# A change to a kernel

A Trainium2 kernel in Tile for eight cores. Each change is traced through the code before it is run; then its result is given, and at the end why.

## The inputs

From the reference program:

~~~python
D_MODEL = 2048
BATCH = 1
SEQ = 256
DEPTH = 2
N_A_LAYERS = max(1, DEPTH // 2)
N_B_LAYERS = DEPTH - N_A_LAYERS
S5_GROUP_CH = 16
S5_GROUPS = D_MODEL // S5_GROUP_CH
S5_STATE = 64
HEAD_DIM = 128
N_HEADS = D_MODEL // HEAD_DIM
N_KV_HEADS = 4
DILATED_PATTERNS = ((128, 1), (512, 4), (2048, 16))
N_GROUPS = len(DILATED_PATTERNS)
FFN_HIDDEN = ((8 * D_MODEL // 3 + 255) // 256) * 256
EPS = 1e-6
NEG_INF = -1e30
kernel_name = "yoco_s5_dilated_attention_hybrid"
_drawn_inputs = setup_float32
def setup_float32(seed: int = 0) -> dict:
    key = jax.random.key(0)
    ks = jax.random.split(key, 24)
    f32 = jnp.float32
    def nrm(k, shape, scale):
        return jax.random.normal(k, shape, f32) * scale
    na, nbl, D, F = N_A_LAYERS, N_B_LAYERS, D_MODEL, FFN_HIDDEN
    G, P, C = S5_GROUPS, S5_STATE, S5_GROUP_CH
    x = nrm(ks[0], (BATCH, SEQ, D), 1.0)
    n_idx = jnp.arange(P, dtype=f32)
    s5_lam_re = -0.5 + nrm(ks[1], (na, G, P), 0.01)
    s5_lam_im = math.pi * n_idx + nrm(ks[2], (na, G, P), 0.01)
    s5_log_dt = jax.random.uniform(ks[3], (na, G), f32, math.log(1e-3), math.log(1e-1))
    s5_b_re = nrm(ks[4], (na, G, P, C), (2 * C) ** -0.5)
    s5_b_im = nrm(ks[5], (na, G, P, C), (2 * C) ** -0.5)
    s5_c_re = nrm(ks[6], (na, G, C, P), (2 * P) ** -0.5)
    s5_c_im = nrm(ks[7], (na, G, C, P), (2 * P) ** -0.5)
    s5_d = nrm(ks[8], (na, D), 1.0)
    s5_w_glu = nrm(ks[9], (na, D, 2 * D), D ** -0.5)
    a_norm_mix = 1.0 + nrm(ks[10], (na, D), 0.02)
    ffn_norm = 1.0 + nrm(ks[11], (DEPTH, D), 0.02)
    ffn_w_in = nrm(ks[12], (DEPTH, D, 2 * F), D ** -0.5)
    ffn_w_out = nrm(ks[13], (DEPTH, F, D), F ** -0.5)
    b_norm_mix = 1.0 + nrm(ks[14], (nbl, D), 0.02)
    attn_w_q = nrm(ks[15], (nbl, D, N_GROUPS * N_HEADS * HEAD_DIM), D ** -0.5)
    attn_w_o = nrm(ks[16], (nbl, N_HEADS * HEAD_DIM, D), (N_HEADS * HEAD_DIM) ** -0.5)
    kv_norm = 1.0 + nrm(ks[17], (D,), 0.02)
    w_kv = nrm(ks[18], (D, 2 * N_KV_HEADS * HEAD_DIM), D ** -0.5)
    final_norm = 1.0 + nrm(ks[19], (D,), 0.02)
    return {"x": x, "s5_lam_re": s5_lam_re, "s5_lam_im": s5_lam_im, "s5_log_dt": s5_log_dt,
            "s5_b_re": s5_b_re, "s5_b_im": s5_b_im, "s5_c_re": s5_c_re, "s5_c_im": s5_c_im,
            "s5_d": s5_d, "s5_w_glu": s5_w_glu, "a_norm_mix": a_norm_mix,
            "ffn_norm": ffn_norm, "ffn_w_in": ffn_w_in, "ffn_w_out": ffn_w_out,
            "b_norm_mix": b_norm_mix, "attn_w_q": attn_w_q, "attn_w_o": attn_w_o,
            "kv_norm": kv_norm, "w_kv": w_kv, "final_norm": final_norm}
def setup_float32(seed=0):
    import zlib
    import numpy as np
    out = dict(_drawn_inputs(seed))
    spreads = {}
    factors = {'s5_lam_re': 8.0,
     's5_b_re': 3.469,
     's5_b_im': 3.482,
     's5_c_re': 3.502,
     's5_c_im': 3.472,
     'a_norm_mix': 6.004,
     'ffn_norm': 2.867,
     'b_norm_mix': 8.0,
     'kv_norm': 8.0,
     'final_norm': 2.913}
    for name, (base, spread) in spreads.items():
        noise = np.random.default_rng([zlib.crc32(name.encode()), seed]).standard_normal(out[name].shape)
        drawn = base * np.exp(spread * noise) if base else spread * noise
        out[name] = jnp.asarray(drawn.astype(out[name].dtype))
    for name, factor in factors.items():
        out[name] = (out[name] * factor).astype(out[name].dtype)
    return out
def setup_inputs():
    return {k: jnp.asarray(v).astype(jnp.bfloat16) for k, v in setup_float32(0).items()}
~~~

## The kernel

This version passes the check below. Parts that the changes do not touch are left out, as marked.

~~~python
import math
import ml_dtypes
import numpy as np
from concourse import mybir
import concourse.bass as bass
F16 = mybir.dt.float16
F32 = mybir.dt.float32
BF = mybir.dt.bfloat16
U16 = mybir.dt.uint16
ACT = mybir.ActivationFunctionType
OP = mybir.AluOpType
AX = mybir.AxisListType
C3 = ("core_a", "core_b", "hbm")
GROUPS = [list(range(8))]
EPS = 1e-6
HID = 704
# ... lines 17 to 25 stand in the diff
        "s5_b_re": (None, C3, None, None), "s5_b_im": (None, C3, None, None),
        "s5_c_re": (None, C3, None, None), "s5_c_im": (None, C3, None, None),
        "s5_d": (None, C3), "a_norm_mix": (None, C3), "ffn_norm": (None, C3),
        "final_norm": (C3,),
        "ffn_w_out": (None, C3, None), "attn_w_o": (None, None, C3),
    }
def _consts():
    p = np.arange(128)
    c16 = np.zeros((128, 400), np.float16)
    c16[:, :128] = np.eye(128)
    c16[(p + 64) % 128, 128 + p] = 1.0
    c16[:, 256:272] = (p[:, None] % 16 == np.arange(16)[None])
    c16[:, 272:400] = (p[:, None] // 16 == p[None] // 16)
    c32 = np.zeros((128, NC32), np.float32)
    c32[:, 0] = np.where(p < 64, 1.0, -1.0)
    c32[:, 1] = -0.5
    c32[:, 2] = -c32[:, 0]
    c32[:, 3] = math.pi / 2
    c32[:, 4:36] = np.arange(1, 33)[None]
    c32[:, 36:45] = np.arange(9)[None]
    c32[:, 45:54] = np.arange(9)[None] / TWO_PI
    c32[:, 54] = c32[:, 0] * TURN
# ... lines 48 to 53 stand in the diff
    for qb, kb in ((0, 0), (1, 0), (1, 1)):
        d = (128 * qb + p)[:, None] - (128 * kb + p)[None]
        for ok in ((d >= 0) & (d <= 128), (d >= 0) & (d % 4 == 0), (d >= 0) & (d % 16 == 0)):
            out.append(np.where(ok, 0.0, -1e30))
# ... lines 58 to 70 stand in the diff
        sb = es.enter_context(tc.sbuf_pool(name="sb", bufs=1))
        wk = es.enter_context(tc.sbuf_pool(name="wk", bufs=2))
        s5es = ExitStack()
        s5p = s5es.enter_context(tc.sbuf_pool(name="s5p", bufs=1))
        ps = es.enter_context(tc.psum_pool(name="ps", bufs=1))
        def mm(name, shape=(128, 512), dt=F32):
            return ps.tile(list(shape), dt, name=name, tag="mm", bufs=7)
# ... lines 78 to 116 stand in the diff
        xr = sb.tile([128, 2, 256], BF, name="xr")
        cb = sb.tile([128, 1152], BF, name="cb")
        gL = sb.tile([128, 256], BF, name="gL")
        colv = lambda ap: ap.rearrange("(k p) -> p k", p=128)
        with nc.allow_non_contiguous_dma(reason="per-partition vectors"):
            SP.dma_start(out=dsk[:], in_=colv(ins["s5_d"][0]))
        MASK = [cb[:, 0:384], cb[:, 384:1152]]
        wq_insts = []
        gate = [None, 0]
        SYNC = mybir.DependencyInfo(mybir.DependencyClass.Sync, mybir.DependencyReason.DATA)
        def wdma(out, in_, depth=3):
            d = SP.dma_start(out=out, in_=in_)
            if gate[1]:
                tc.add_manual_dep(d.ins, gate[0].ins.name, SYNC, reason="exchange first")
                gate[1] -= 1
            if len(wq_insts) >= depth:
                tc.add_manual_dep(d.ins, wq_insts[-depth].ins.name, SYNC, reason="few weight loads in flight")
            wq_insts.append(d)
        def bcast(h, ev, msg):
            with tc.collective(replica_groups=GROUPS, stream=f"half{h}", shared_outs=[ev[:]], sems=1) as cc:
                inc = cc.remote_dma_broadcast_einops(ev[:].bitcast(U16), msg.bitcast(U16), remote_sem=cc.sems[0], repeat="R p f -> S p R f")
                cc.wait_inc(cc.sems[0], inc, acquire=[ev[:]])
        def a2a(h, ev, msg):
            with tc.collective(replica_groups=GROUPS, stream=f"half{h}", shared_outs=[ev[:]], sems=1) as cc:
                inc = cc.remote_dma_broadcast_einops(ev[:], msg, remote_sem=cc.sems[0], rearrange="R p S f -> S p R f")
                cc.wait_inc(cc.sems[0], inc, acquire=[ev[:]])
        small = lambda name, n=1, dt=F32: wk.tile([128, n], dt, name=name, bufs=4)
        def rsqrt_mean(out, ss, n):
            t = wk.tile([128, n], F32, name="rst", bufs=4)
            V.tensor_scalar(t[:], ss, 1.0 / 2048, EPS, OP.mult, OP.add)
            P.tensor_tensor(out, t[:], MHALF.broadcast_to([128, n]), OP.pow)
        def exchange(parts):
            with tc.collective(replica_groups=GROUPS, shared_outs=[ev[:] for ev, _, _ in parts], sems=len(parts)) as cc:
                incs = []
                for i, (ev, msg, a) in enumerate(parts):
                    if a:
                        incs.append(cc.remote_dma_broadcast_einops(ev[:], msg, remote_sem=cc.sems[i], rearrange="R p S f -> S p R f"))
                    else:
                        incs.append(cc.remote_dma_broadcast_einops(ev[:].bitcast(U16), msg.bitcast(U16), remote_sem=cc.sems[i], repeat="R p f -> S p R f"))
                for i, (ev, _, _) in enumerate(parts):
                    cc.wait_inc(cc.sems[i], incs[i], acquire=[ev[:]])
        ET = mybir.EngineType
        stile = lambda shape, dt, name, **kw: s5p.tile(list(shape), dt, name=name, **kw)
        bc = lambda ap, ax, shape: ap.unsqueeze(ax).broadcast_to(list(shape))
        u32 = lambda ap: ap.bitcast(mybir.dt.uint32)
        def f32v(gt, name):
            o = sb.tile(list(gt.shape), F32, name=name)
            V.tensor_copy(o[:], gt[:])
            return o
        wm_ps = mm("wm_ps")
        def warm(n):
            for _ in range(n):
                T.matmul(wm_ps[:, 0:128], lhsT=I16, rhs=I16, start=True, stop=True)
        with tc.manual_schedule(engines={ET.PE, ET.Activation, ET.DVE, ET.Pool}):
            Bz = stile([128, 2, 1152], F16, "Bz")
            V.memset(Bz[:].bitcast(F32), 0.0)
            St = stile([128, 16, 33], F16, "St")
            V.memset(St[:, :, 0], 0.0)
            m8 = stile([128, 16, 32], F32, "m8")
            V.memset(m8[:, :, 0], 0.0)
            l_ps = tr("l_ps", (128, 2, 16), BF)
            for a in range(2):
                T.transpose(l_ps[:, a, :], lam[:, 2 * a:2 * a + 2, :].rearrange("g a p -> g (a p)"), IB[0:16, 0:16])
            dt_ = stile([128, 16], F32, "dt_")
            S.activation(dt_[:], ldt[:], ACT.Exp)
            LR = stile([128, 2, 16], F32, "LR")
# ... lines 183 to 198 stand in the diff
            ssl = stile([128, 1], F32, "ssl")
            junk = stile([128, 512], BF, "junk")
            gate[:] = [V.scalar_tensor_tensor(junk[:], xs[:], 1.0, xs[:], OP.mult, OP.mult, accum_out=ssl[:]), 3]
            wglu = sb.tile([128, 16, 512], BF, name="wglu")
            wg_v = ins["s5_w_glu"][0].rearrange("(k p) c -> p k c", p=128)
            for q in range(4):
                for v in range(2):
                    wdma(wglu[:, 4 * q:4 * q + 4, 256 * v:256 * v + 256],
                         wg_v[:, 4 * q:4 * q + 4, bass.ds(pid * 256 + 2048 * v, 256)])
            wdma(xr[:], ins["x"][0].rearrange("(h p) c -> p h c", h=2)[:, :, bass.ds(pid * 256, 256)])
            win = [None, None]
            def load_in(l, lo=0, hi=16):
                if lo == 0:
                    win[l] = sb.tile([128, 16, 2 * HID], BF, name=f"win{l}", tag="win")
                v = ins["ffn_w_in"][l].rearrange("(k p) c -> p k c", p=128)
                n = 1 if l else 2
                for q in range(lo, hi, n):
                    m = min(q + n, hi)
                    for u in range(2):
                        wdma(win[l][:, q:m, HID * u:HID * u + HID],
                             v[:, q:m, bass.ds(pid * HID + 5632 * u, HID)], depth=4 if l else 3)
            small_loads = [(gQ[0:16, :], ins["b_norm_mix"][0].rearrange("(k p) -> k p", p=128)),
                           (gQ[16:32, :], ins["kv_norm"][:].rearrange("(k p) -> k p", p=128))]
            small_loads += [(gF[:, l], colv(ins["ffn_norm"][l])) for l in range(2)]
            with nc.allow_non_contiguous_dma(reason="per-partition vectors"):
                for o, i in small_loads:
                    tc.add_manual_dep(SP.dma_start(out=o, in_=i).ins, wq_insts[-1].ins.name, SYNC, reason="not needed early")
            load_in(0, 0, 8)
# ... lines 227 to 241 stand in the diff
            warm(6)
            c_ps = tr("c_ps", (128, 2, 2, 128), BF)
            for w in range(2):
                for hf in range(2):
                    T.transpose(c_ps[:, w, hf, :], cn[:, hf, w:w + 2, :].rearrange("q a p -> q (a p)"), IB)
            bX = stile([128, 2, 16, 16], F16, "bX")
            cT = stile([128, 2, 16, 16], F16, "cT")
            S.copy(bX[:, 0].rearrange("p c g -> p g c"), bn[:])
# ... lines 250 to 267 stand in the diff
            V.tensor_tensor(ft[:, 2], ft[:, 2], LR[:, 1], OP.mult)
            V.tensor_tensor(ft[:, 3], ft[:, 3], ft[:, 4], OP.add)
            V.tensor_tensor(ft[:, 2], ft[:, 5], ft[:, 2], OP.subtract)
            V.tensor_tensor(f[:, 0], ft[:, 3], ft[:, 1], OP.mult)
            V.tensor_tensor(f[:, 1], ft[:, 2], ft[:, 1], OP.mult)
            V.tensor_scalar_mul(f[:, 3], f[:, 0], NSGN)
            V.tensor_scalar_mul(f[:, 2], f[:, 1], NSGN)
            warm(24)
            ss_ps = tr("ss_ps", (128, 2, 2), F32)
            for R in range(8):
# ... lines 278 to 351 stand in the diff
            S.preload_act_table(ACT.Gelu_apprx_tanh)
            BD = stile([128, 2, 8, 128], F16, "BD")
            ksb = stile([128, 2, 128], F16, "ksb")
            def kern(hf):
                k_ps = mm("k_ps", (128, 128))
                for g in range(8):
                    for w in range(2):
                        T.matmul(k_ps[:], lhsT=Bz[:, hf, g * 128:g * 128 + 128],
                                 rhs=ct[:, w, 0:8, :, 8 * hf + g].rearrange("p k c -> p (k c)"), start=g == 0 and w == 0, stop=False)
                T.matmul(k_ps[:, 0:16], lhsT=I16, rhs=dm[:, hf], start=False, stop=True)
                S.copy(ksb[:, hf], k_ps[:])
            def blockdiag(hf):
# ... lines 364 to 372 stand in the diff
                    T.matmul(ut_ps[:, hf, s, :], lhsT=h0n[:, s, 128 * hf:128 * hf + 128], rhs=I16, start=True, stop=True)
            uT = stile([128, 2, 128, 2], F16, "uT")
            S.copy(uT[:].rearrange("p h t s -> p h s t"), ut_ps[:])
            uTv = uT[:].rearrange("p h (j q) s -> p h j (q s)", q=4)
# ... lines 377 to 390 stand in the diff
                    T.matmul(y_pss[hf][:, :, tau:8], lhsT=BD[:, hf, tau, :], rhs=uTv[:, hf, :, 0:8 - tau],
                             start=tau == 0, stop=False, skip_group_check=True)
            intra(0)
            ys_ps = mm("ys_ps", (128, 4, 128))
            for g in range(16):
                b, gq = g // 4, g % 4
# ... lines 397 to 403 stand in the diff
            g_ps = tr("g_ps", (128, 32), BF)
            T.transpose(g_ps[:], gQ[:], IB[0:32, 0:32])
            V.tensor_copy(gN[:].rearrange("p t k -> p (t k)"), g_ps[:])
            z = stile([128, 2, 2, 128], F16, "z")
            for hf in range(2):
                y_ps = y_pss[hf]
                for hi in range(2):
                    b = 2 * hf + hi
                    for i in range(8):
                        T.matmul(y_ps[64 * hi:64 * hi + 64, :, i], lhsT=ys[:, i].rearrange("p g c -> p (g c)"),
                                 rhs=I16[:, 32 * b:32 * b + 32], start=False, stop=(i == 7 and hi == 1), skip_group_check=True)
                gate[:] = [S.activation(z[:, :, hf, :], y_ps[:].rearrange("p (h a) i -> p h (a i)", h=2), ACT.Gelu_apprx_tanh), 3]
            warm(40)
        load_in(0, 8, 13)
        evz, evx, evp, evo = {}, {}, {}, {}
        def recv(tag, n):
            return (lt if tag[0] == "q" else sb).tile([128, 8, n], F16, name="ev_" + tag, tag="ev_" + tag, bufs=1)
        for h in range(2):
            evz[h] = recv(f"c{h}", 256)
        exchange([(evz[h], z[:, h].rearrange("p k t -> p (k t)"), False) for h in range(2)])
        s5es.close()
        lt = es.enter_context(tc.sbuf_pool(name="lt", bufs=1, reuse_waits="tile"))
        def load_out(l):
            w = lt.tile([128, 6, 2048], BF, name=f"wout{l}", tag="wout")
            src = ins["ffn_w_out"][l]
            for a in range(5):
# ... lines 430 to 434 left out
        wq = lt.tile([128, 16, 3, 256], BF, name="wq")
        wkv = lt.tile([128, 16, 2, 128], BF, name="wkv")
        wo = lt.tile([128, 16, 256], BF, name="wo")
        wout = [None, None]
        def load_attn():
            wq_v = ins["attn_w_q"][0].rearrange("(k p) (g c) -> p k g c", p=128, g=3)
            wkv_v = ins["w_kv"][:].rearrange("(k p) (t c) -> p k t c", p=128, t=2)
# ... lines 442 to 448 left out
        def load_o():
            wo_v = ins["attn_w_o"][0].rearrange("(k p) c -> p k c", p=128)
            for q in range(4):
                wdma(wo[:, 4 * q:4 * q + 4, :], wo_v[:, 4 * q:4 * q + 4, :], depth=4)
        def scale_kv():
            for kt in range(16):
                S.mul(wkv[:, kt].bitcast(F16), wkv[:, kt], gN[:, 1, kt:kt + 1])
# ... lines 456 to 459 left out
        def norm_post(h, gain):
# ... lines 461 to 465 left out
            for k in range(2):
                T.transpose(t_ps[:, k, :], x16[:, 128 * k:128 * k + 128], I16)
# ... lines 468 to 477 left out
        def row_scale(ev):
            ss = small("ss")
            V.tensor_reduce(ss[:], ev[:, :, 256:258].bitcast(F32).rearrange("p r o -> p (r o)"), AX.X, OP.add)
# ... lines 481 to 488 left out
        def residual(h, p, name, last=False):
            old = xcur[h]
            if not last:
                x16s[h] = wk.tile([128, 256], F16, name="x16")
                V.tensor_tensor(x16s[h][:], p, old[:], OP.add)
            def late():
                xcur[h] = wk.tile([128, 256], F32, name=name, tag="xres", bufs=6)
                V.tensor_tensor(xcur[h][:], p, old[:], OP.add)
# ... lines 497 to 499 left out
        def glu(h, mid=nop):
            p = mm("glu_ps")
            for kt in range(16):
                T.matmul(p[:], lhsT=act_half(evz[h], kt), rhs=wglu[:, kt, :], start=kt == 0, stop=kt == 15)
# ... lines 504 to 506 left out
            S.activation(th[:], p[:, 256:512], ACT.Tanh, scale=0.5)
            t = wk.tile([128, 256], F32, name="glu_t")
            V.scalar_tensor_tensor(t[:], th[:], 1.0, p[:, 0:256], OP.add, OP.mult)
            x16 = wk.tile([128, 256], F16, name="x16")
            V.scalar_tensor_tensor(x16[:], t[:], 0.5, xr[:, h], OP.mult, OP.add)
            x16s[h] = x16
            def late():
                xcur[h] = wk.tile([128, 256], F32, name="x1", tag="xres", bufs=6)
                V.scalar_tensor_tensor(xcur[h][:], t[:], 0.5, xr[:, h], OP.mult, OP.add)
            xlate[h] = late
        a16s, aTs = {}, {}
        def a_tr(h, bi):
            c0, cw_ = CHUNKS[bi]
            t_ps = tr("a_ps", (128, 2, 128), F16)
            T.transpose(t_ps[:, 0, :], a16s[h][:, c0:c0 + 128], I16)
            if cw_ == 256:
                T.transpose(t_ps[:, 1, :], a16s[h][:, c0 + 128:c0 + 256], I16)
            else:
                for i in range(2):
                    T.transpose(t_ps[64 * i:64 * i + 64, 1, :], a16s[h][:, 640:704], I16)
            V.tensor_copy(aTs[h][:, 2 * bi:2 * bi + 2, :], t_ps[:])
        def ffn_in(h, l, ev, mids, at={}, before_last=nop):
# ... lines 529 to 532 left out
            for bi, (c0, cw_) in enumerate(CHUNKS):
                if bi == 2:
                    before_last()
                p = mm("in_ps", (128, 2, cw_))
                for kt in range(16):
                    T.matmul(p[:], lhsT=act_half(ev, kt), rhs=w[:, kt, :].rearrange("p (u c) -> p u c", u=2)[:, :, c0:c0 + cw_],
# ... lines 539 to 541 left out
                    if (bi, kt) in at:
                        at[bi, kt]()
                sg = wk.tile([128, 256], F32, name="sg")
                S.activation(sg[:, 0:cw_], p[:, 0, :], ACT.Silu, scale=r[:])
                V.scalar_tensor_tensor(a16s[h][:, c0:c0 + cw_], p[:, 1, :], r[:], sg[:, 0:cw_], OP.mult, OP.mult)
                mids[bi]()
        evc = {}
        def out_k(h, l, p, kt, start, stop):
            o, cols, hi = p
            if kt < 5:
                T.matmul(o, lhsT=aTs[h][:, kt, :], rhs=cols(wout[l][:, kt, 1024 * hi:1024 * hi + 1024]), start=start, stop=stop)
            else:
                m = slice(64 * hi, 64 * hi + 64)
                T.matmul(o, lhsT=aTs[h][m, 5, :], rhs=cols(wout[l][m, 5, 0:1024]), start=start, stop=stop)
        def ffn_out(h, l, mids, first=nop, inner=nop):
            pm = wk.tile([128, 8, 256], F16, name="pm", tag="pm")
            done = 0
            def evict(done, b, p):
                (V.tensor_copy if done == 3 else S.copy)(pm[:, 2 * b:2 * b + 2, :].rearrange("p a c -> p (a c)"), p)
                mids[done]()
            held = []
            for q in range(2):
                pp = []
                for hi in range(2):
                    pp.append((mm("out_ps")[:], lambda w: w[:, 512 * q:512 * q + 512], hi))
# ... lines 567 to 592 left out
        def ffn_sum(h):
            s_ps = mm("s_ps", (128, 256))
            for R in range(8):
                T.matmul(s_ps[:], lhsT=I16, rhs=evc[h][:, R, :], start=R == 0, stop=R == 7)
            residual(h, s_ps[:], "x2")
        def ffn_sum_v(h):
            t4 = wk.tile([128, 4, 256], F16, name="t4", bufs=1)
            V.tensor_tensor(t4[:], evc[h][:, 0:4, :], evc[h][:, 4:8, :], OP.add)
            V.tensor_tensor(t4[:, 0:2], t4[:, 0:2], t4[:, 2:4], OP.add)
            t1 = wk.tile([128, 256], F32, name="t1", bufs=1)
            def rest(last=False):
                V.tensor_tensor(t1[:], t4[:, 0], t4[:, 1], OP.add)
                residual(h, t1[:], "x2", last)
            return rest
        kT = sb.tile([128, 256], F16, name="kT")
        vv = sb.tile([128, 2, 128], F16, name="vv")
        rs, sqs, k16s, qTs, oms = {}, {}, {}, {}, {}
        att = {}
        def kv(h, ev, mid=nop, pre=nop):
# ... lines 612 to 615 left out
            kv_ps = mm("kv_ps", (128, 256))
            for kt in range(16):
                T.matmul(kv_ps[:], lhsT=act_half(ev, kt), rhs=wkv[:, kt].rearrange("p t c -> p (t c)").bitcast(F16), start=kt == 0, stop=kt == 15)
# ... lines 619 to 622 left out
            S.mul(vv[:, h, :], kv_ps[:, 128:256], r[:])
            qTs[h] = wk.tile([128, 3, 2, 128], F16, name="qT")
            oms[h] = wk.tile([128, 2, 128], F16, name="om")
        def k_tr(h):
            kt_ps = tr("kt_ps", (128, 128), F16)
            T.transpose(kt_ps[:], k16s[h][:], I16)
            V.tensor_copy(kT[:, 128 * h:128 * h + 128], kt_ps[:])
        def qproj(h, ev, g, at={}):
            q_ps = mm("q_ps", (128, 2, 128))
            for j in range(2):
                for kt in range(16):
                    T.matmul(q_ps[:, j, :], lhsT=wq[:, kt, g, 128 * j:128 * j + 128].bitcast(F16), rhs=act_half(ev, kt), start=kt == 0, stop=kt == 15)
                    if (j, kt) in at:
                        at[j, kt]()
            S.copy(qTs[h][:, g], q_ps[:])
        def scores(h, j):
            sp = []
            for b in range(h + 1):
                s_ps = mm("sc_ps", (128, 384))
                sp.append(s_ps)
                T.matmul(s_ps[:], lhsT=IB, rhs=MASK[h][:, 384 * b:384 * b + 384], start=True, stop=False, skip_group_check=True)
                for g in range(3):
                    T.matmul(s_ps[:, 128 * g:128 * g + 128], lhsT=qTs[h][:, g, j, :], rhs=kT[:, 128 * b:128 * b + 128],
# ... lines 646 to 650 left out
            if h:
                V.scalar_tensor_tensor(nb[:], nm[:, 0:1], nm[:, 1:2], sqs[h][:], OP.min, OP.mult)
            else:
                V.tensor_tensor(nb[:], nm[:], sqs[h][:], OP.mult)
            pr = wk.tile([128, 2, 384], F16, name="pr")
            l = small("l", 2)
            for b in range(h + 1):
                S.activation(pr[:, b], sp[b][:], ACT.Exp, bias=nb[:], scale=sqs[h][:], accum_out=l[:, b:b + 1])
            att[h, j] = (pr, l)
        def softmax_sum(h, j):
            pr, l = att[h, j]
            if h:
                V.tensor_tensor(l[:, 0:1], l[:, 0:1], l[:, 1:2], OP.add)
# ... lines 664 to 666 left out
            V.tensor_scalar_mul(dg[:], I16, rl[:])
            att[h, j] = (pr, dg)
        pts = {}
        def p_tr(h, j):
            pr, dg = att[h, j]
            pt_ps = mm("pt_ps", (128, 2, 128))
            for b in range(h + 1):
                for g in range(3):
                    T.matmul(pt_ps[:, b, :], lhsT=pr[:, b, 128 * g:128 * g + 128], rhs=dg[:], start=g == 0, stop=g == 2)
            pt = pts[j] = wk.tile([128, 2, 128], F16, name="pt")
            V.tensor_copy(pt[:, 0:h + 1], pt_ps[:, 0:h + 1])
        def p_v(h, j):
            o_ps = mm("o_ps", (128, 128))
            for b in range(h + 1):
                T.matmul(o_ps[:], lhsT=vv[:, b, :], rhs=pts[j][:, b, :], start=b == 0, stop=b == h)
            S.copy(oms[h][:, j, :], o_ps[:])
# ... lines 683 to 685 left out
        def wo_mm(h):
            p = mm("wo_ps", (128, 256))
            for kt in range(16):
                T.matmul(p[:], lhsT=act_half(evo[h], kt), rhs=wo[:, kt, :], start=kt == 0, stop=kt == 15)
            residual(h, p[:], "x3")
        def final_msg(x, msg, c0, n, ssq):
            sqj = wk.tile([128, 256], F32, name="sqj")
            S.activation(sqj[:, 0:n], x[:], ACT.Square, accum_out=ssq.bitcast(F32))
            V.tensor_tensor(msg[:, 0:n], x[:], gL[:, c0:c0 + n], OP.mult)
        def final_r(ssq):
            ss = small("ssf")
            V.tensor_reduce(ss[:], ssq.bitcast(F32), AX.XY, OP.add)
# ... lines 698 to 700 left out
        def final_ob(h, r, ev):
            ob = wk.tile([128, 8, 256], BF, name="ob", tag="pm")
            ov = outs[0][0, 128 * h:128 * h + 128, :].rearrange("t (r c) -> t r c", c=256)
            for i, (rs_, eng) in enumerate(((slice(5, 8), S.mul), (slice(0, 2), V.tensor_scalar_mul), (slice(2, 5), V.tensor_scalar_mul))):
                eng(ob[:, rs_], ev[:, rs_, 0:256], r[:])
                (SP if i else S).dma_start(out=ov[:, rs_], in_=ob[:, rs_])
# ... lines 707 to 711 left out
        def ffn_out_split(h, l, mid):
            pms = []
            for c in range(2):
                pm = lt.tile([128, 8, 128], F16, name="pmh", tag="pmh", bufs=2)
                parts = []
                for r0_, nr in (((0, 4), (4, 4)) if c == 0 else ((0, 4), (4, 2), (6, 2))):
                    pick = lambda w, r=r0_ % 4, nr=nr, c=c: w.rearrange("p (r c) -> p r c", c=256)[:, r:r + nr, 128 * c:128 * c + 128]
                    parts.append((r0_, nr, (mm("out_ps", (128, nr * 128))[:], pick, r0_ // 4)))
# ... lines 720 to 730 left out
                for r0_, nr, p in parts:
# ... lines 732 to 734 left out
                    (V.tensor_copy if r0_ == 4 else S.copy)(pm[:, r0_:r0_ + nr, :].rearrange("p a c -> p (a c)"), p[0])
# ... lines 736 to 738 left out
        def tail():
            fa = wk.tile([128, 258], F16, name="fmsg", tag="msg0")
            def mid():
                sum_a[0](last=True)
                final_msg(xcur[0], fa, 0, 256, fa[:, 256:258])
# ... lines 744 to 749 left out
            with tc.collective(replica_groups=GROUPS, shared_outs=[e[:] for e in (eva, evd[0], evd[1], evb)], sems=5) as cc:
                def a2a_(i, ev, msg):
                    return cc.remote_dma_broadcast_einops(ev, msg, remote_sem=cc.sems[i], rearrange="R p S f -> S p R f")
                def bc_(i, ev, msg):
                    return cc.remote_dma_broadcast_einops(ev.bitcast(U16), msg.bitcast(U16), remote_sem=cc.sems[i], repeat="R p f -> S p R f")
                def got(i, inc, ev):
                    cc.wait_inc(cc.sems[i], inc, acquire=[ev])
                sent = [(bc_(0, eva[:], fa[:]), eva), (a2a_(1, evd[0][:], pms[0][:]), evd[0]), (a2a_(2, evd[1][:], pms[1][:]), evd[1])]
                for i, (inc, ev) in enumerate(sent):
                    got(i, inc, ev[:])
                incs = []
                for c in range(2):
                    s_ps = mm("s_ps", (128, 128))
                    T.matmul(s_ps[:], lhsT=I16, rhs=x16s[1][:, 128 * c:128 * c + 128], start=True, stop=False)
                    for R in range(8):
                        T.matmul(s_ps[:], lhsT=I16, rhs=evd[c][:, R, :], start=False, stop=R == 7)
                    if c == 0:
                        warm(8)
                    V.tensor_tensor(fb[c][:, 0:128], s_ps[:], gL[:, 128 * c:128 * c + 128], OP.mult)
                    sqj = wk.tile([128, 256], F32, name="sqj")
                    S.activation(sqj[:, 0:128], s_ps[:], ACT.Square, scale=2048.0 ** -0.5, accum_out=ssq[:, c:c + 1])
                    if c == 0:
                        V.tensor_scalar_add(ssq[:, 0:1], ssq[:, 0:1], EPS / 8)
# ... lines 773 to 776 left out
                for c, (inc, cols) in enumerate(incs):
# ... lines 778 to 780 left out
            V.tensor_reduce(ss[:], evb[:, :, 256:260].bitcast(F32), AX.XY, OP.add)
            rb = wk.tile([128, 1], F32, name="r", bufs=6)
            P.tensor_tensor(rb[:], ss[:], MHALF, OP.pow)
            final_ob(1, rb, evb)
        with tc.manual_schedule(engines={ET.PE, ET.Activation, ET.DVE, ET.Pool}):
# ... lines 786 to 788 left out
            ffn_in(0, 0, ex[0], [nop, nop, nop], at={(0, 4): send(1, gF32[:, 0])})
# ... lines 790 to 792 left out
            def load_l1():
                load_in(1, 0, 3)
                wdma(cb[:], nc.inline_tensor(cbn, name="cbn")[:])
                wdma(gL[:], ins["final_norm"][:].partition_broadcast(128))
# ... lines 797 to 804 left out
            qproj(0, ex[0], 1, at={(0, 12): send(1, None)})
            qproj(0, ex[0], 2)
            kv(1, ex[1], mid=lambda: (scores(0, 0), scores(0, 1), softmax_sum(0, 0), softmax_sum(0, 1)))
            qproj(1, ex[1], 0, at={(0, 8): lambda: p_tr(0, 0), (1, 0): lambda: p_tr(0, 1), (1, 5): lambda: p_v(0, 0),
# ... lines 809 to 812 left out
            qproj(1, ex[1], 2, at={(0, 9): send(0, gF32[:, 1])})
# ... lines 814 to 816 left out
            ffn_in(0, 1, ex[0], [nop, nop, nop],
                   at={(0, 7): lambda: (softmax_sum(1, 0), softmax_sum(1, 1), p_tr(1, 0)), (0, 10): lambda: (p_tr(1, 1), p_v(1, 0)),
# ... lines 819 to 821 left out
~~~

## The check

Each version is built for the chip and then run in the instruction-level simulator with its race detector on. The run must end, and the outputs must be finite and agree with the reference within bounds. A version can fail by a data race, a semaphore race, a deadlock, NaN or inf, wrong values, a read of memory that it has not written, or a refusal by the build. The simulator fills memory that was never written with NaN and refuses most reads of bytes that still belong to an earlier tile. Tile gives a tile its slot at its first write; tiles of one tag take their slots in the order in which the code first writes them, while other ready work may be reordered; a deadlock over slots is found when the kernel is built.

## Change 1, to the kernel above

~~~diff
--- before.py
+++ after.py
@@ -17,9 +17,8 @@
 CHUNKS = ((0, 256), (256, 256), (512, 192))
 TWO_PI = 2.0 * math.pi
 MAGIC = 12582912.0
-NC32 = 58
+NC32 = 60
 TURN = 6.2831845
-CB0 = 400 + 2 * NC32
 def input_shard_spec():
     return {
         "s5_lam_re": (None, C3, None), "s5_lam_im": (None, C3, None), "s5_log_dt": (None, C3),
@@ -48,6 +47,8 @@
     c32[:, 55] = -c32[:, 54]
     c32[:, 56] = (p // 4) % 2 == 0
     c32[:, 57] = (p // 4) % 2 == 1
+    c32[:, 58] = MAGIC
+    c32[:, 59] = -MAGIC
     sel = np.zeros((128, 240))
     sel[p, 112 + p // 8] = 1.0
     out = []
@@ -58,13 +59,12 @@
     bf = lambda a: a.astype(ml_dtypes.bfloat16)
     pb = np.zeros((128, 128))
     pb[(p + 64) % 128, p] = 1.0
-    words = [c16.view(np.uint16), np.ascontiguousarray(c32).view(np.uint16), bf(np.eye(128)).view(np.uint16), bf(pb).view(np.uint16),
-             bf(sel).view(np.uint16)]
-    return np.ascontiguousarray(np.concatenate(words, axis=1)), bf(np.concatenate(out, axis=1))
+    cat = lambda *w: np.ascontiguousarray(np.concatenate([a.view(np.uint16) for a in w], axis=1))
+    return cat(np.ascontiguousarray(c32), bf(np.eye(128))), cat(c16, bf(pb), bf(sel)), bf(np.concatenate(out, axis=1))
 def kernel(tc, ins, outs):
     nc = tc.nc
     V, S, P, T, SP = nc.vector, nc.scalar, nc.gpsimd, nc.tensor, nc.sync
-    c16n, cbn = _consts()
+    c32n, c16n, cbn = _consts()
     from contextlib import ExitStack
     es = ExitStack()
     with es:
@@ -78,39 +78,42 @@
         def tr(name, shape=(128, 1024), dt=F16):
             return ps.tile(list(shape), dt, name=name, tag="tr", bufs=1)
         pid = SP.partition_id()
-        cw = sb.tile([128, c16n.shape[1]], U16, name="cw")
-        SP.dma_start(out=cw[:], in_=nc.inline_tensor(c16n, name="c16n")[:])
+        S.preload_act_table(ACT.Exp)
         lam = s5p.tile([16, 4, 64], BF, name="lam")
-        S.dma_start(out=lam[:, 0:2, :], in_=ins["s5_lam_re"][0].unsqueeze(1).broadcast_to([16, 2, 64]))
+        SP.dma_start(out=lam[:, 0:2, :], in_=ins["s5_lam_re"][0].unsqueeze(1).broadcast_to([16, 2, 64]))
         SP.dma_start(out=lam[:, 2:4, :], in_=ins["s5_lam_im"][0].unsqueeze(1).broadcast_to([16, 2, 64]))
         ldt = s5p.tile([128, 16], BF, name="ldt")
-        S.dma_start(out=ldt[:], in_=ins["s5_log_dt"][0].partition_broadcast(128))
-        S.preload_act_table(ACT.Exp)
+        SP.dma_start(out=ldt[:], in_=ins["s5_log_dt"][0].partition_broadcast(128))
+        cv = sb.tile([128, c32n.shape[1]], U16, name="cv")
+        SP.dma_start(out=cv[:], in_=nc.inline_tensor(c32n, name="c32n")[:])
+        cw = sb.tile([128, c16n.shape[1]], U16, name="cw")
         I16 = cw[:, 0:128].bitcast(F16)
         PERM = cw[:, 128:256].bitcast(F16)
         M16 = cw[:, 256:272].bitcast(F16)
         GMC = cw[:, 272:400].bitcast(F16)
-        c32 = cw[:, 400:400 + 2 * NC32].bitcast(F32)
-        IB = cw[:, CB0:CB0 + 128].bitcast(BF)
-        PERMB = cw[:, CB0 + 128:CB0 + 256].bitcast(BF)
+        c32 = cv[:, 0:2 * NC32].bitcast(F32)
+        IB = cv[:, 2 * NC32:2 * NC32 + 128].bitcast(BF)
+        PERMB = cw[:, 400:528].bitcast(BF)
         SGN, MHALF, NSGN, HPI = (c32[:, i:i + 1] for i in range(4))
         JT = c32[:, 4:36]
         KV, KT = c32[:, 36:45], c32[:, 45:54]
+        MAGB, NMAGB = c32[:, 58:59], c32[:, 59:60]
         SGNT, NSGNT, PAR = c32[:, 54:55], c32[:, 55:56], c32[:, 56:58]
-        SEL = cw[:, CB0 + 256:CB0 + 496].bitcast(BF)
+        SEL = cw[:, 528:768].bitcast(BF)
         xs = s5p.tile([128, 512], BF, name="xs")
         SP.dma_start(out=xs[:], in_=ins["x"][0][bass.ds(pid * 32, 32), :].rearrange("t (q c) -> (t q) c", q=4))
+        SP.dma_start(out=cw[:], in_=nc.inline_tensor(c16n, name="c16n")[:])
         xv = ins["x"][0].rearrange("(p s) c -> p s c", s=2)
         xo = s5p.tile([128, 2, 256], BF, name="xo")
         bn = s5p.tile([128, 16, 16], BF, name="bn")
         P.dma_start(out=bn[0:64], in_=ins["s5_b_re"][0].rearrange("g p c -> p g c"))
         P.dma_start(out=bn[64:128], in_=ins["s5_b_im"][0].rearrange("g p c -> p g c"))
         cn = s5p.tile([128, 2, 3, 64], BF, name="cn")
-        for i, n in enumerate(("re", "im", "re")):
-            SP.dma_start(out=cn[:, :, i], in_=ins["s5_c_" + n][0].rearrange("(h g) c p -> (g c) h p", h=2))
         SP.dma_start(out=xo[:], in_=xv[:, :, bass.ds(pid * 256, 256)])
         gA = s5p.tile([128, 256], BF, name="gA")
         SP.dma_start(out=gA[:], in_=ins["a_norm_mix"][0].partition_broadcast(128))
+        for i, n in enumerate(("re", "im", "re")):
+            SP.dma_start(out=cn[:, :, i], in_=ins["s5_c_" + n][0].rearrange("(h g) c p -> (g c) h p", h=2))
         dsk = s5p.tile([128, 2], BF, name="dsk")
         gF = sb.tile([128, 2, 2], BF, name="gF")
         gQ = s5p.tile([32, 128], BF, name="gQ")
@@ -183,16 +186,20 @@
             V.tensor_copy(LR[:], l_ps[:])
             la = stile([128, 2, 16], F32, "la")
             V.tensor_tensor(la[:], LR[:], bc(dt_[:], 1, (128, 2, 16)), OP.mult)
-            E = stile([128, 2, 9, 16], F32, "E")
-            for ri in (1, 0):
-                V.tensor_tensor(E[:, ri], bc(la[:, ri], 1, (128, 9, 16)), bc(KT if ri else KV, 2, (128, 9, 16)), OP.mult)
             mag = stile([128, 9, 16], F32, "mag")
-            S.activation(mag[:], E[:, 0], ACT.Exp)
+            V.memset(mag[:, 0], 1.0)
+            S.activation(mag[:, 1], la[:, 0], ACT.Exp)
+            S.preload_act_table(ACT.Sin)
+            E = stile([128, 9, 16], F32, "E")
+            V.tensor_tensor(E[:], bc(la[:, 1], 1, (128, 9, 16)), bc(KT, 2, (128, 9, 16)), OP.mult)
             ang = stile([128, 2, 9, 16], F32, "ang")
             at = stile([128, 9, 16], F32, "at")
-            V.tensor_scalar(at[:], E[:, 1], MAGIC, MAGIC, OP.add, OP.subtract)
-            V.tensor_tensor(ang[:, 0], E[:, 1], at[:], OP.subtract)
+            V.tensor_scalar(at[:], E[:], MAGIC, MAGIC, OP.add, OP.subtract)
+            V.tensor_tensor(mag[:, 2], mag[:, 1], mag[:, 1], OP.mult)
+            V.tensor_tensor(ang[:, 0], E[:], at[:], OP.subtract)
+            V.tensor_tensor(mag[:, 3:5], mag[:, 1:3], bc(mag[:, 2], 1, (128, 2, 16)), OP.mult)
             V.tensor_scalar(u32(ang[:, 1]), u32(ang[:, 0]), 0x7FFFFFFF, None, OP.bitwise_and)
+            V.tensor_tensor(mag[:, 5:9], mag[:, 1:5], bc(mag[:, 4], 1, (128, 4, 16)), OP.mult)
             sc = stile([128, 2, 9, 16], F32, "sc")
             S.activation(sc[:, 1], ang[:, 0], ACT.Sin, scale=TURN)
             S.activation(sc[:, 0], ang[:, 1], ACT.Sin, scale=-TURN, bias=HPI)
@@ -227,15 +234,18 @@
             ph = stile([128, 2, 16, 32], F32, "ph")
             pht = stile([128, 16, 32], F32, "pht")
             ssa = stile([128, 8, 1], F32, "ssa")
+            P.tensor_tensor(ph[:, 1], bc(ang[:, 0, 8], 2, (128, 16, 32)), bc(JT, 1, (128, 16, 32)), OP.mult)
             exchange([(ssa, ssl[:], False)])
-            P.tensor_tensor(ph[:, 1], bc(ang[:, 0, 8], 2, (128, 16, 32)), bc(JT, 1, (128, 16, 32)), OP.mult)
+            xg = stile([128, 2, 256], F32, "xg")
+            P.tensor_tensor(xg[:], xo[:], bc(gA[:], 1, (128, 2, 256)), OP.mult)
+            S.activation(pht[:], ph[:, 1], ACT.Identity, bias=MAGB)
+            S.activation(pht[:], pht[:], ACT.Identity, bias=NMAGB)
+            P.tensor_tensor(ph[:, 0], ph[:, 1], pht[:], OP.subtract)
             ft = stile([128, 6, 16], F32, "ft")
             V.tensor_tensor(ft[:, 0], LR[:, 0], LR[:, 0], OP.mult)
             V.tensor_tensor(ft[:, 1], LR[:, 1], LR[:, 1], OP.mult)
             V.tensor_tensor(ft[:, 0], ft[:, 0], ft[:, 1], OP.add)
             V.reciprocal(ft[:, 1], ft[:, 0])
-            xg = stile([128, 2, 256], F32, "xg")
-            V.tensor_tensor(xg[:], xo[:], bc(gA[:], 1, (128, 2, 256)), OP.mult)
             warm(12)
             bs_ps = mm("bs_ps", (128, 256))
             T.matmul(bs_ps[:], lhsT=PERMB, rhs=bn[:].rearrange("p g c -> p (g c)"), start=True, stop=True)
@@ -250,18 +260,17 @@
             PW = stile([128, 2, 9, 16], F32, "PW")
             sse = stile([128, 2, 8], F32, "sse")
             sst = stile([128, 2, 2, 8], BF, "sst")
-            V.tensor_tensor(sse[:], bc(ssa[:].rearrange("p r o -> p (r o)"), 1, (128, 2, 8)), bc(PAR, 2, (128, 2, 8)), OP.mult)
             V.tensor_tensor(PW[:], sc[:], bc(mag[:], 1, (128, 2, 9, 16)), OP.mult)
-            V.tensor_copy(sst[:, 0], sse[:])
             S.copy(cT[:].rearrange("p w c g -> p w g c"), c_ps[:].rearrange("p w h (g c) -> p w (h g) c", c=16))
             PC = stile([128, 2, 9, 16], F16, "PC")
             S.mul(PC[:, 1], PW[:, 1], -1.0)
             S.copy(bX[:, 1].rearrange("p c g -> p g c"), bs_ps[:].rearrange("p (g c) -> p g c", c=16))
             S.mul(PC[:, 0], PW[:, 0], SGN)
-            S.copy(m8[:, :, 1:32], bc(mag[:, 8], 2, (128, 16, 31)))
+            S.activation(ph[:, 1], ph[:, 0], ACT.Abs)
+            PH = stile([128, 3, 16, 32], F16, "PH")
+            S.activation(PH[:, 2], ph[:, 0], ACT.Sin, scale=NSGNT)
             f = stile([128, 4, 16], F32, "f")
             V.tensor_scalar_add(ft[:, 2], PW[:, 0, 1], -1.0)
-            V.tensor_tensor(sst[:, 1], sse[:], sst[:, 0], OP.subtract)
             V.tensor_tensor(ft[:, 4], PW[:, 1, 1], LR[:, 1], OP.mult)
             V.tensor_tensor(ft[:, 3], ft[:, 2], LR[:, 0], OP.mult)
             V.tensor_tensor(ft[:, 5], PW[:, 1, 1], LR[:, 0], OP.mult)
@@ -278,74 +287,76 @@
                 T.matmul(ss_ps[:], lhsT=SEL[:, 112 - 16 * R:240 - 16 * R], rhs=sst[:, :, :, R], start=R == 0, stop=R == 7)
             rtc = stile([128, 2, 2], F32, "rtc")
             rt = stile([128, 2], F32, "rt")
+            r0 = stile([128, 2], F32, "r0")
             fa = stile([128, 2, 2, 8, 16], F32, "fa")
             V.tensor_tensor(fa[:, 0], PW[:, :, 0:8], bc(f[:, 0:2], 2, (128, 2, 8, 16)), OP.mult)
-            V.tensor_copy(rtc[:], ss_ps[:])
             V.tensor_tensor(fa[:, 1], PW[:, :, 0:8], bc(f[:, 2:4], 2, (128, 2, 8, 16)), OP.mult)
-            V.tensor_tensor(rt[:], rtc[:, 0], rtc[:, 1], OP.add)
             PF = stile([128, 2, 8, 16], F16, "PF")
             V.tensor_tensor(PF[:, 0], fa[:, 0, 0], fa[:, 0, 1], OP.subtract)
-            V.tensor_scalar(rt[:], rt[:], 1.0 / 2048, EPS, OP.mult, OP.add)
             V.tensor_tensor(PF[:, 1], fa[:, 1, 0], fa[:, 1, 1], OP.add)
-            r0 = stile([128, 2], F32, "r0")
+            V.tensor_tensor(sse[:], bc(ssa[:].rearrange("p r o -> p (r o)"), 1, (128, 2, 8)), bc(PAR, 2, (128, 2, 8)), OP.mult)
+            V.tensor_copy(sst[:, 0], sse[:])
+            V.tensor_tensor(sst[:, 1], sse[:], sst[:, 0], OP.subtract)
             ct = stile([128, 2, 9, 16, 16], F16, "ct")
             bt = stile([128, 2, 8, 16, 16], F16, "bt")
             def b_part(gh, w):
                 gs = slice(8 * gh, 8 * gh + 8)
                 V.tensor_tensor(bt[:, w, :, :, gs], bc(bX[:, w, :, gs], 1, (128, 8, 16, 8)), bc(PF[:, w, :, gs], 2, (128, 8, 16, 8)), OP.mult)
+            def ct_part(eng, w, k0, k1):
+                n = k1 - k0
+                eng.tensor_tensor(ct[:, w, k0:k1], bc(cT[:, w], 1, (128, n, 16, 16)), bc(PC[:, w, k0:k1], 2, (128, n, 16, 16)), OP.mult)
             b_part(0, 0)
+            V.tensor_copy(rtc[:], ss_ps[:])
+            V.tensor_tensor(rt[:], rtc[:, 0], rtc[:, 1], OP.add)
+            V.tensor_scalar(rt[:], rt[:], 1.0 / 2048, EPS, OP.mult, OP.add)
             b_part(0, 1)
             b_part(1, 0)
             b_part(1, 1)
-            P.tensor_tensor(ct[:, 1, 0:4], bc(cT[:, 1], 1, (128, 4, 16, 16)), bc(PC[:, 1, 0:4], 2, (128, 4, 16, 16)), OP.mult)
+            ct_part(P, 1, 0, 2)
             P.tensor_tensor(r0[:], rt[:], MHALF.broadcast_to([128, 2]), OP.pow)
-            P.tensor_tensor(ct[:, 1, 4:9], bc(cT[:, 1], 1, (128, 5, 16, 16)), bc(PC[:, 1, 4:9], 2, (128, 5, 16, 16)), OP.mult)
+            ct_part(P, 1, 2, 9)
             h0 = stile([128, 16, 2, 16], F16, "h0")
             for s in range(2):
-                V.tensor_scalar_mul(h0[:, :, 1 - s, :], xg[:, s, :].rearrange("p (g c) -> p g c", c=16), r0[:, s:s + 1])
-            V.tensor_scalar(pht[:], ph[:, 1], MAGIC, MAGIC, OP.add, OP.subtract)
-            V.tensor_tensor(ph[:, 0], ph[:, 1], pht[:], OP.subtract)
-            for hf in range(2):
-                gs = slice(8 * hf, 8 * hf + 8)
-                V.tensor_tensor(Bz[:, hf].rearrange("p (a b) -> p a b", b=144)[:, :, 0:16],
-                                bt[:, 0, 0, :, gs].rearrange("p c g -> p g c"), bt[:, 1, 0, :, gs].rearrange("p c g -> p g c"), OP.add)
-            dm = stile([128, 2, 16], F16, "dm")
-            V.tensor_tensor(dm[:], bc(M16, 1, (128, 2, 16)), bc(dsk[:], 2, (128, 2, 16)), OP.mult)
+                S.mul(h0[:, :, 1 - s, :], xg[:, s, :].rearrange("p (g c) -> p g c", c=16), r0[:, s:s + 1])
             BmT = stile([128, 16, 128], F16, "BmT")
             warm(20)
-            for q in range(4):
+            def b_tr(q):
                 b_ps = mm("b_ps", (128, 4, 128))
                 for g in range(4):
                     for w in range(2):
                         T.matmul(b_ps[:, g, :], lhsT=bt[:, w, :, :, 4 * q + g].rearrange("p k c -> p (k c)"), rhs=I16, start=w == 0, stop=w == 1)
                 S.copy(BmT[:, 4 * q:4 * q + 4, :], b_ps[:])
+            b_tr(0)
+            b_tr(1)
             u_ps = mm("u_ps", (128, 16, 32))
             for g in range(16):
                 for q in range(4):
                     T.matmul(u_ps[32 * (3 - q):32 * (3 - q) + 32, g, :], lhsT=h0[:, g].rearrange("p s c -> p (s c)"), rhs=I16[:, q::4],
                              start=True, stop=True)
+            S.activation(PH[:, 0], ph[:, 1], ACT.Sin, scale=-TURN, bias=HPI)
+            b_tr(2)
+            b_tr(3)
             warm(14)
+            for hf in range(2):
+                gs = slice(8 * hf, 8 * hf + 8)
+                V.tensor_tensor(Bz[:, hf].rearrange("p (a b) -> p a b", b=144)[:, :, 0:16],
+                                bt[:, 0, 0, :, gs].rearrange("p c g -> p g c"), bt[:, 1, 0, :, gs].rearrange("p c g -> p g c"), OP.add)
             U = stile([128, 16, 32], F16, "U")
             V.tensor_copy(U[:], u_ps[:])
-            V.tensor_scalar(u32(ph[:, 1]), u32(ph[:, 0]), 0x7FFFFFFF, None, OP.bitwise_and)
-            PH = stile([128, 3, 16, 32], F16, "PH")
-            S.activation(PH[:, 2], ph[:, 0], ACT.Sin, scale=NSGNT)
-            S.activation(PH[:, 0], ph[:, 1], ACT.Sin, scale=-TURN, bias=HPI)
+            dm = stile([128, 2, 16], F16, "dm")
+            V.tensor_tensor(dm[:], bc(M16, 1, (128, 2, 16)), bc(dsk[:], 2, (128, 2, 16)), OP.mult)
+            ct_part(V, 0, 0, 9)
             S.activation(PH[:, 1], ph[:, 0], ACT.Sin, scale=SGNT)
-            P.tensor_tensor(ct[:, 0, 0:5], bc(cT[:, 0], 1, (128, 5, 16, 16)), bc(PC[:, 0, 0:5], 2, (128, 5, 16, 16)), OP.mult)
+            S.copy(m8[:, :, 1:32], bc(mag[:, 8], 2, (128, 16, 31)))
             v_ps = mm("v_ps", (128, 16, 32))
             for g in range(16):
                 T.matmul(v_ps[:, g, :], lhsT=BmT[:, g, :], rhs=U[:, g, :], start=True, stop=True)
             va = stile([128, 2, 16, 32], F16, "va")
             V.tensor_tensor(va[:, 1], v_ps[:], PH[:, 2], OP.mult)
             V.tensor_tensor(va[:, 0], v_ps[:], PH[:, 0], OP.mult)
-            warm(14)
-            d_ps = mm("d_ps")
-            for i, w in ((1, PERM), (0, I16)):
-                T.matmul(d_ps[:], lhsT=w, rhs=va[:, i].rearrange("p g j -> p (g j)"), start=i == 1, stop=i == 0)
-            V.tensor_tensor(ct[:, 0, 5:9], bc(cT[:, 0], 1, (128, 4, 16, 16)), bc(PC[:, 0, 5:9], 2, (128, 4, 16, 16)), OP.mult)
             Cp = stile([128, 8, 16, 16], F16, "Cp")
-            P.tensor_tensor(Cp[:, 0:5], ct[:, 0, 1:6], ct[:, 1, 1:6], OP.add)
+            for k0 in (0, 4):
+                P.tensor_tensor(Cp[:, k0:k0 + 4], ct[:, 0, k0 + 1:k0 + 5], ct[:, 1, k0 + 1:k0 + 5], OP.add)
             h0n = stile([128, 2, 256], F16, "h0n")
             for s in range(2):
                 S.mul(h0n[:, s, :], xg[:, s, :], r0[:, s:s + 1])
@@ -364,9 +375,13 @@
                 V.tensor_tensor(BD[:, hf].rearrange("p t (g c) -> p t g c", c=16),
                                 bc(ksb[:, hf].rearrange("p (t c) -> p t c", c=16), 2, (128, 8, 8, 16)),
                                 bc(GMC.rearrange("p (g c) -> p g c", c=16), 1, (128, 8, 8, 16)), OP.mult)
+            kern(0)
+            d_ps = mm("d_ps")
+            for i, w in ((1, PERM), (0, I16)):
+                T.matmul(d_ps[:], lhsT=w, rhs=va[:, i].rearrange("p g j -> p (g j)"), start=i == 1, stop=i == 0)
             w16 = stile([128, 16, 32], F16, "w16")
             V.tensor_tensor_scan(w16[:].rearrange("p g j -> p (g j)"), m8[:].rearrange("p g j -> p (g j)"), d_ps[:], 0.0, OP.mult, OP.add)
-            kern(0)
+            kern(1)
             ut_ps = mm("ut_ps", (128, 2, 2, 128))
             for hf in range(2):
                 for s in range(2):
@@ -377,14 +392,12 @@
             we = stile([128, 2, 16, 32], F16, "we")
             V.tensor_tensor(we[:, 0], w16[:], PH[:, 0], OP.mult)
             V.tensor_tensor(we[:, 1], w16[:], PH[:, 1], OP.mult)
-            V.tensor_tensor(Cp[:, 5:8], ct[:, 0, 6:9], ct[:, 1, 6:9], OP.add)
             blockdiag(0)
+            blockdiag(1)
             st_ps = mm("st_ps", (128, 16, 32))
             for i, w in enumerate((I16, PERM)):
                 T.matmul(st_ps[:], lhsT=w, rhs=we[:, i], start=i == 0, stop=i == 1)
             S.copy(St[:, :, 1:33], st_ps[:])
-            kern(1)
-            blockdiag(1)
             y_pss = [mm("y_ps", (128, 32, 8)) for _ in range(2)]
             def intra(hf):
                 for tau in range(8):
@@ -397,7 +410,7 @@
                 T.matmul(ys_ps[32 * b:32 * b + 32, gq, :], lhsT=St[:, g, 0:32],
                          rhs=Cp[:, :, :, g].rearrange("p k c -> p (k c)"), start=True, stop=True)
             ys = stile([128, 8, 4, 16], F16, "ys")
-            V.tensor_copy(ys[:].rearrange("p i g c -> p g i c"), ys_ps[:].rearrange("p g (i c) -> p g i c", c=16))
+            S.copy(ys[:].rearrange("p i g c -> p g i c"), ys_ps[:].rearrange("p g (i c) -> p g i c", c=16))
             intra(1)
             gF32 = f32v(gF, "gF32")
             gN = sb.tile([128, 2, 16], F32, name="gN")
~~~

### Trace

1. The hunks in order.
   - Lines 17-25: `NC32` 58 to 60; `CB0` removed.
   - Constants: columns 58 and 59 hold `MAGIC` and `-MAGIC`; `_consts` returns three arrays.
   - Loads: `cw` splits into `cv` and `cw`; `lam` and `ldt` move to the `SP` queue; views are renumbered; the `cn` loads move later.
   - Line 183: `mag` comes from repeated products; `E` becomes [128, 9, 16].
   - Line 227: `ph[:, 1]` moves ahead of the exchange; `xg` moves to `P`; `pht` and `ph[:, 0]` move to `S` and `P`.
   - Line 250: the `sse`, `sst[:, 0]` and `sst[:, 1]` writes are deleted; the `m8` copy leaves; `Abs` and the `PH[:, 2]` Sin arrive.
   - Line 278: `sse` and `sst` are written after the `PF` lines; `rtc`, `rt`, `ct`, `Bz`, `U`, `dm`, `PH`, `m8`, `Cp` and `d_ps` are reordered.
   - Lines 364-397: `kern(0)`, `kern(1)` and the `blockdiag` calls are reordered; the `ys` copy moves to `S`.

2. Constant layout. `cat(np.ascontiguousarray(c32), bf(np.eye(128)))` has 60 x 2 = 120 words plus 128, so 248. `c32 = cv[:, 0:2 * NC32]` takes 0 to 120 and `IB` takes 120 to 248. `cat(c16, bf(pb), bf(sel))` has 400 + 128 + 240 = 768; `PERMB` is 400:528 and `SEL` is 528:768. `CB0` has no remaining printed use. Every view matches its array.

3. Load order. Is any view of `cw` read before `SP.dma_start(out=cw[:], ...)`? Between the tile call and that DMA the code only forms views. `I16` is first read in `warm`, called later. `IB`, for the `l_ps` transposes, comes from `cv`, loaded earlier. The moved `cn` loads still precede the `c_ps` transposes. This closes.

4. Powers of `mag`. Index 0 is a memset of 1.0 and index 1 is the Exp of `la[:, 0]`. `mag[:, 2]` is index 1 squared. `mag[:, 3:5]` is indices 1 and 2 times index 2, giving powers 3 and 4. `mag[:, 5:9]` is indices 1 to 4 times index 4, giving 5 to 8. All nine are written before `PW` reads them. The table preload of `Sin` stands after the Exp that needs its own table.

5. Phase reduction. `pht` becomes `ph[:, 1] + MAGIC` in fp32 and then minus `MAGIC` through `bias=NMAGB`. The Trainium skill on ScalarE says that the affine step is an fp32 fused multiply-add with one rounding, so the add rounds to an integer as the vector form did, and the `pht` tile is F32. `ph[:, 0]` is the subtraction on `P`, which reads `ph[:, 1]` before the later `Abs` overwrites it in trace order. All its operands are SBUF, which `P` may use. `xg` on `P` reads `xo` and `gA`, both loaded, and writes F32. These close.

6. The `sst` move. Who writes `sst` before the PE reads it? The read is the context line `T.matmul(ss_ps[:], lhsT=SEL[:, 112 - 16 * R:240 - 16 * R], rhs=sst[:, :, :, R], start=R == 0, stop=R == 7)`. Before the change three lines of the 250 hunk filled it: the `sse` product, `V.tensor_copy(sst[:, 0], sse[:])` and the subtract into `sst[:, 1]`. All three are deleted there.

7. The lines between that hunk and the matmuls are printed: four `ft` lines, `f[:, 0]` to `f[:, 3]`, `warm(24)`, `ss_ps = tr(...)` and `for R in range(8):`. None names `sst`. In the 250 hunk itself the only surviving line is `sst = stile([128, 2, 2, 8], BF, "sst")`, which writes nothing. The new writes come after `V.tensor_tensor(PF[:, 1], ...)`, below the matmul loop.

8. Run the loop. At R = 0 the matmul takes `sst[:, :, :, 0]`, shape [128, 2, 2], from a tile with no earlier write. R = 4 takes `sst[:, :, :, 4]` and R = 7 takes `sst[:, :, :, 7]`; all are equally unwritten. The tile is allocated once, outside any loop, in `s5p` with `bufs=1`, so no earlier trip left a valid value under this name.

9. Could Tile reorder the writes ahead of the matmuls? Dependencies follow the traced order. The later `sst[:, 0]` write comes after a read of the same bytes, so it is a write after a read and would wait for the PE rather than lead it. The block is also under `tc.manual_schedule` for PE and DVE. Nothing makes the PE wait for the three vector lines. Moreover the tile receives its slot only at its first write, which is traced after its first read.

10. Is it a deadlock instead? The three writes depend on `ssa` and `PAR`, and on the preceding reads. The PE matmuls depend on `SEL` and `ss_ps`, whose `tr` slot is freed by the `cT` copy from `c_ps`. No cycle forms, so the fault is the read itself, and otherwise NaN would flow through `rtc`, `rt` and `r0` into `h0`.

11. Does the `rtc` move hide it? `V.tensor_copy(rtc[:], ss_ps[:])` now stands after `b_part(0, 0)`, so the vector stream has the correct order sst, then rtc. That suggests where the matmuls would have had to stand, but the loop remains above both.

12. The remaining reorderings. `b_tr(0)` to `b_tr(3)` read `bt`, written by the four `b_part` calls. `ct_part(V, 0, 0, 9)` covers ct[:, 0], and `ct_part(P, 1, 0, 2)` with `ct_part(P, 1, 2, 9)` covers ct[:, 1]. `Cp` with k0 = 4 reads indices 5 to 8, in range. `PH[:, 0]` reads the `Abs` result. `m8[:, :, 1:32]` is filled before the scan. `kern(0)` and `kern(1)` read `Bz`, `ct` and `dm`, all written earlier.

13. PSUM turnover. `kern(0)` now takes an `mm` slot before `d_ps`; `ksb` drains it, and the scan drains `d_ps`. `wm_ps` holds one of the seven slots, and the two `y_ps` tiles plus `ys_ps` take three, with the others released by reads printed above them. `S.copy` of `ys` reads PSUM, which ScalarE may do. No stop is found here.

14. Weighing. The constants, the powers, the phases and the PSUM order hold. The certain fault is that the eight `ss_ps` matmuls read `sst` before any line has written it, on every schedule. NaN would only be its consequence, so the forecast is an unwritten read, met at R = 0.

Verdict before the run: it reads memory that it has not written, or goes out of bounds (chance of passing: 3 in 100).

### Result

The version read memory that it had not written, or went out of bounds.

~~~text
concourse.bass_interp.WorkerFailure: Worker process crashed during simulation: 1 (exit code 1), 2 (exit code 1), 3 (exit code 1), 4 (exit code 1), 5 (exit code 1), 6 (exit code 1), 7 (exit code 1), 8 (exit code 1)
Worker 1 raised RuntimeError: Attempt to read data for sbuf tensor sst_248 (id: 45) accessed memory that's uninitialized
(The other workers' errors are in this exception's `raised`, and on stderr.)
~~~

## Trying a fix

Steps 6 to 8 found this fault. Worker 1 names `sst_248` (id 45), the `sst` tile read by the `ss_ps` matmuls. Those matmuls have to follow the subtract into `sst[:, 1]`; moving them there keeps the change's vector order.

~~~diff
--- before.py
+++ after.py
@@ -283,7 +283,4 @@
             V.tensor_scalar_mul(f[:, 2], f[:, 1], NSGN)
             warm(24)
-            ss_ps = tr("ss_ps", (128, 2, 2), F32)
-            for R in range(8):
-                T.matmul(ss_ps[:], lhsT=SEL[:, 112 - 16 * R:240 - 16 * R], rhs=sst[:, :, :, R], start=R == 0, stop=R == 7)
             rtc = stile([128, 2, 2], F32, "rtc")
             rt = stile([128, 2], F32, "rt")
@@ -298,4 +295,7 @@
             V.tensor_copy(sst[:, 0], sse[:])
             V.tensor_tensor(sst[:, 1], sse[:], sst[:, 0], OP.subtract)
+            ss_ps = tr("ss_ps", (128, 2, 2), F32)
+            for R in range(8):
+                T.matmul(ss_ps[:], lhsT=SEL[:, 112 - 16 * R:240 - 16 * R], rhs=sst[:, :, :, R], start=R == 0, stop=R == 7)
             ct = stile([128, 2, 9, 16, 16], F16, "ct")
             bt = stile([128, 2, 8, 16, 16], F16, "bt")
~~~

Both halves of `sst` are then written before the first matmul, and `rtc` still reads `ss_ps` afterwards. No other PE instruction stands between the old and new places, so the PE order and the order of first writes under tag `tr` stay the same. No tile is added. The chain from `ssa` through `sst`, `ss_ps`, `rt` and `r0` to `h0` has no cycle. What remains is a second fault in the later reordering that the crash hid. Chance of passing: 88 in 100.

The patched version passed the check.

The run confirms that the eight matmuls may follow the subtract into `sst[:, 1]`; the patched version was not run on a chip. The patch cures the fault: the same sums now read written bytes, and no part of the change is given up. Putting the three vector writes back above the `f` lines would also mend it, but would undo that reordering.

## Why change 1 failed

The deciding rule comes from the check: a matmul's read of a tile that was never written is refused. Tile takes its dependencies from traced order, so it adds no wait for a write traced after the read. Before the change, the three vector writes stood above the loop, and the PE waited for them.

A chip would be harmed as well: the matmuls would sum whatever bytes lie there into `rtc`, `rt` and the scale `r0`. That follows from the code; not run on a chip.

The trace in hindsight. The forecast was right. Steps 6 to 8 decided it, and step 9 rightly kept the later writes from moving ahead. Step 11 placed the loop between `sst` and `rtc`, where the patched version has it.

Two details need correction, and neither touches the verdict. Step 7 counts four `ft` lines between the hunk and the matmuls, where three are printed. Step 3 says that only views are formed between the `cw` tile call and its DMA, where the `xs` tile and its load stand too; no view of `cw` is read there. The result settles the doubt in step 10: the build finished and the simulator stopped on the read. The patched version keeps the remaining changes, so the check found no fault in the matters of steps 2 to 5, 12 and 13. The pass also bears out step 13's forecast of no stop.

To carry over. When a change moves the lines that fill a tile later in the code, look for every reader of that tile between the old place and the new one, on other engines too; each reader that needs those values has to stand below the writes, whether the reader moves down or the writes go back up.
